# A change to a kernel

A Trainium2 kernel in Tile. Each change is traced through the code before it is run; then its result is given, and at the end why.

## The inputs

From the reference program:

~~~python
D_MODEL = 1024
BATCH = 1
SEQ = 512
DEPTH = 4
N_MIXERS = 3
EXPAND = 2
D_INNER = EXPAND * D_MODEL
CONF_KERNEL = 31
SHORT_KERNEL = 3
FOX_HEADS = 16
FOX_HEAD_DIM = D_INNER // FOX_HEADS
Q_BLOCK = 128
NORM_EPS = 1e-6
N_A = (DEPTH + 2) // 3
N_B = (DEPTH + 1) // 3
N_C = DEPTH // 3
kernel_name = "hybrid_conformer_fox_shortconv_trunk"
_drawn_inputs = setup_inputs
def setup_inputs(seed: int = 0) -> dict:
    key = jax.random.key(seed)
    ks = jax.random.split(key, 20)
    f32 = jnp.float32
    nrm = lambda k, shape, s: jax.random.normal(k, shape, f32) * s
    d, e, h = D_MODEL, D_INNER, FOX_HEADS
    return {
        "x": jax.random.normal(ks[0], (BATCH, SEQ, d), f32),
        "a_norm": 1.0 + nrm(ks[1], (N_A, d), 0.05),
        "a_w_in": nrm(ks[2], (N_A, d, 3 * e), d ** -0.5),
        "a_conv_w": nrm(ks[3], (N_A, CONF_KERNEL, e), CONF_KERNEL ** -0.5),
        "a_conv_b": nrm(ks[4], (N_A, e), 0.01),
        "a_ln_g": 1.0 + nrm(ks[5], (N_A, e), 0.05),
        "a_ln_b": nrm(ks[6], (N_A, e), 0.01),
        "a_w_out": nrm(ks[7], (N_A, e, d), e ** -0.5),
        "b_norm": 1.0 + nrm(ks[8], (N_B, d), 0.05),
        "b_w_in": nrm(ks[9], (N_B, d, 4 * e + h), d ** -0.5),
        "b_f_bias": 2.0 + nrm(ks[10], (N_B, h), 0.5),
        "b_q_norm": 1.0 + nrm(ks[11], (N_B, FOX_HEAD_DIM), 0.05),
        "b_k_norm": 1.0 + nrm(ks[12], (N_B, FOX_HEAD_DIM), 0.05),
        "b_w_out": nrm(ks[13], (N_B, e, d), e ** -0.5),
        "c_norm": 1.0 + nrm(ks[14], (N_C, d), 0.05),
        "c_w_in": nrm(ks[15], (N_C, d, 4 * e), d ** -0.5),
        "c_conv_w": nrm(ks[16], (N_C, SHORT_KERNEL, e), SHORT_KERNEL ** -0.5),
        "c_w_out": nrm(ks[17], (N_C, e, d), e ** -0.5),
    }
def setup_inputs(seed=0):
    import zlib
    import numpy as np
    out = dict(_drawn_inputs(seed))
    spreads = {}
    factors = {'a_conv_b': 4.901, 'a_ln_b': 8.0, 'b_q_norm': 4.501, 'b_k_norm': 5.144}
    for name, (base, spread) in spreads.items():
        noise = np.random.default_rng([zlib.crc32(name.encode()), seed]).standard_normal(out[name].shape)
        drawn = base * np.exp(spread * noise) if base else spread * noise
        out[name] = __import__('jax').numpy.asarray(drawn.astype(out[name].dtype))
    for name, factor in factors.items():
        out[name] = (out[name] * factor).astype(out[name].dtype)
    return out
~~~

## The kernel

This version passes the check below.

~~~python
import heapq
from contextlib import ExitStack
import numpy as np
import concourse.bass as bass
import concourse.tile as tile
from concourse import mybir
from concourse._compat import with_exitstack
from concourse.masks import make_identity
F32 = mybir.dt.float32
F32R = mybir.dt.float32r
AF = mybir.ActivationFunctionType
A = mybir.AluOpType
P = 128
T = 512
D = 1024
ND = D // P
E = 2048
NE = E // P
HD = 128
KC = 31
EPS = 1e-6
NEG = -1e30
LAYERS = ("A", "B", "C", "A")
LAG = 5
POOL_TAPS = 5
PE_TILES = (5, 10)
NL = (KC + 1) // 2
_VEC = {}
_n = 0
for _name, _w in (
    ("norm0", ND), ("norm1", ND), ("norm2", ND), ("norm3", ND),
    ("conv_w0", NE * KC), ("conv_w3", NE * KC),
    ("conv_b0", NE), ("conv_b3", NE),
    ("ln_g0", NE), ("ln_g3", NE), ("ln_b0", NE), ("ln_b3", NE),
    ("conv_bp0", 2 * len(PE_TILES)), ("conv_bp3", 2 * len(PE_TILES)),
    ("c_conv", NE * 3), ("q_norm", 1), ("k_norm", 1), ("f_bias", 1),
):
    _VEC[_name] = (_n, _w)
    _n += _w
NV = _n
def a_order():
    order = []
    for i in range(NE + LAG):
        if i < NE:
            order += [("val", i), ("gate", i)]
        if i >= LAG:
            order.append(("z", i - LAG))
    return order
def in_order(kind):
    if kind == "A":
        at = {"val": 0, "gate": NE, "z": 2 * NE}
        return [at[n] + i for n, i in a_order()]
    if kind == "B":
        return ["f"] + [n * NE + h for h in range(NE) for n in range(4)]
    return [n * NE + i for i in range(NE) for n in (0, 2, 1, 3)]
N_CHUNKS = sum(len(in_order(k)) + 16 for k in LAYERS)
class Weights:
    RAW, AHEAD = 3, 3
    def __init__(self, tc, pool, dram):
        self.nc, self.pool, self.dram = tc.nc, pool, dram
        self.raw, self.parts, self.at = {}, {}, 0
        self.n_load = self.n_split = 0
        self.lo_engines = None
    def _load(self):
        n = self.n_load
        t = self.pool.tile([P, 1024], F32, tag="w_raw", name=f"w_raw{n}", bufs=self.RAW)
        self.nc.sync.dma_start(t, self.dram[n])
        self.raw[n] = t
        self.n_load += 1
    def _split(self):
        n = self.n_split
        raw = self.raw.pop(n)
        hi = self.pool.tile([P, 1024], F32R, tag="w_hi", name=f"w_hi{n}", bufs=self.AHEAD + 1)
        lo = self.pool.tile([P, 1024], F32R, tag="w_lo", name=f"w_lo{n}", bufs=self.AHEAD + 1)
        self.nc.scalar.copy(hi, raw)
        self.lo_engines[n % len(self.lo_engines)].tensor_tensor(
            lo, raw, hi.bitcast(F32), A.subtract
        )
        self.parts[n] = (hi, lo)
        self.n_split += 1
    def load_ahead(self):
        while self.n_load < min(N_CHUNKS, self.n_split + self.RAW):
            self._load()
    def get(self):
        while self.n_split < min(N_CHUNKS, self.at + self.AHEAD + 1):
            self.load_ahead()
            self._split()
        self.load_ahead()
        p = self.parts.pop(self.at)
        self.at += 1
        return p
class Later:
    STEP = 8 * 0.216
    def __init__(self):
        self.now, self.n, self.todo = 0.0, 0, []
    def at(self, time, fn):
        heapq.heappush(self.todo, (time, self.n, fn))
        self.n += 1
    def after(self, steps, fn):
        self.at(self.now + (steps - 0.5) * self.STEP, fn)
    def step(self):
        self.now += self.STEP
        while self.todo and self.todo[0][0] <= self.now:
            heapq.heappop(self.todo)[2]()
    def drain(self):
        while self.todo:
            heapq.heappop(self.todo)[2]()
@with_exitstack
def trunk(ctx: ExitStack, tc: tile.TileContext, x, w, vec, pw, out):
    nc = tc.nc
    dve, act, pool, pe = nc.vector, nc.scalar, nc.gpsimd, nc.tensor
    keep = ctx.enter_context(tc.tile_pool(name="keep", bufs=1))
    big = ctx.enter_context(tc.tile_pool(name="big", bufs=1))
    stage = ctx.enter_context(tc.tile_pool(name="stage", bufs=1))
    ps = ctx.enter_context(tc.tile_pool(name="ps", bufs=1, space=bass.MemoryType.PSUM))
    scratch = ctx.enter_context(tc.tile_pool(name="scratch", bufs=1, space=bass.MemoryType.DRAM))
    PSUM_BUFS = {"mm": 3, "acc": 2, "tr": 2, "sum": 1}
    N_BIG = 69
    def psum(tag, name):
        return ps.tile([P, T], F32, tag=tag, name=name, bufs=PSUM_BUFS[tag])
    def slot(name, dt=F32):
        return big.tile([P, T], dt, tag="big", name=name, bufs=N_BIG)
    def small(name, n):
        return keep.tile([P, n], F32, name=name)
    vt = small("vt", NV)
    xs = [small(f"x{d}", T) for d in range(ND)]
    ws = Weights(tc, stage, w)
    ws.lo_engines = [pool]
    later = Later()
    n_norm = len(LAYERS) * ND
    nc.scalar.dma_start(vt[:, :n_norm], vec[:, :n_norm])
    ws.load_ahead()
    for d in range(ND):
        nc.scalar.dma_start(xs[d], x[d])
    nc.gpsimd.dma_start(vt[:, n_norm:], vec[:, n_norm:])
    def v(name, i=0, n=1):
        at, _ = _VEC[name]
        return vt[:, at + i : at + i + n]
    ones_d, ones_e, ones_h = small("ones_d", P), small("ones_e", P), small("ones_h", P)
    eps_t = small("eps_t", 1)
    pool.memset(ones_d, 1.0 / D)
    pool.memset(ones_e, 1.0 / E)
    pool.memset(ones_h, 1.0 / HD)
    pool.memset(eps_t, EPS)
    def split(src, name, lo_engine):
        hi, lo = slot(f"{name}_hi", F32R), slot(f"{name}_lo", F32R)
        act.copy(hi, src)
        lo_engine.tensor_tensor(lo, src, hi.bitcast(F32), A.subtract)
        return hi, lo
    def ln_exp():
        act.preload_act_table_set("natural_log_exp_and_others")
    def rsqrt(ms, dst, tmp):
        act.activation(dst, ms, AF.Ln, bias=eps_t, scale=1.0)
        act.activation(dst, dst, AF.Exp, scale=-0.5)
        dve.scalar_tensor_tensor(tmp, ms, EPS, dst, A.add, A.mult)
        dve.scalar_tensor_tensor(tmp, tmp, -0.5, dst, A.mult, A.mult)
        dve.scalar_tensor_tensor(dst, tmp, 1.5, dst, A.add, A.mult)
    def project(dst, h):
        hi, lo = ws.get()
        hh, hl = h
        for a, b in ((hi, hh), (hi, hl), (lo, hh)):
            for k in range(ND):
                pe.matmul(dst, a[:, k * P : (k + 1) * P], b[k],
                          start=a is hi and b is hh and k == 0, stop=a is lo and k == ND - 1)
            later.step()
    class Stream:
        def __init__(self, layer):
            self.layer = layer
            self.hh, self.hl = {}, {}
            self.ssq = slot(f"ssq{layer}")
            self.rstd = None
        def add(self, d):
            g = v(f"norm{self.layer}", d)
            a, b = slot(f"hh{self.layer}_{d}", F32R), slot(f"hl{self.layer}_{d}", F32R)
            act.activation(a, xs[d], AF.Copy, scale=g)
            dve.scalar_tensor_tensor(b, xs[d], g, a.bitcast(F32), A.mult, A.subtract)
            self.hh[d], self.hl[d] = a, b
            if d == 0:
                act.activation(self.ssq, xs[d], AF.Square)
            else:
                sq = slot("sq")
                act.activation(sq, xs[d], AF.Square)
                if d < ND - 1:
                    pool.tensor_tensor(self.ssq, self.ssq, sq, A.add)
                else:
                    self.last = sq
        def norm(self):
            ms = psum("sum", "ms")
            pe.matmul(ms, ones_d, self.ssq, start=True, stop=False)
            pe.matmul(ms, ones_d, self.last, start=False, stop=True)
            self.rstd = slot(f"rstd{self.layer}")
            ln_exp()
            rsqrt(ms, self.rstd, slot("nt"))
        def normalise(self):
            hh, hl = {}, {}
            for d in range(ND):
                f = slot("hn")
                dve.scalar_tensor_tensor(f, xs[d], v(f"norm{self.layer}", d), self.rstd,
                                         A.mult, A.mult)
                hh[d], hl[d] = split(f, f"hn{self.layer}_{d}", pool if d % 2 else dve)
            self.norm_parts = hh, hl
    def out_projection(layer, gh, gl, stages):
        last_layer = layer == len(LAYERS) - 1
        nxt = None if last_layer else Stream(layer + 1)
        half, pairs = ND // 2, NE // 2
        def make(stage, j):
            if 0 <= j < pairs and stage < len(stages):
                for k in (2 * j, 2 * j + 1):
                    stages[stage](k)
        def evac(d, acc):
            dve.tensor_tensor(xs[d], acc, xs[d], A.add)
            if last_layer:
                nc.sync.dma_start(out[d], xs[d])
            else:
                nxt.add(d)
        n = len(stages)
        for j in range(-n, 0):
            for s in range(n):
                make(s, j + n - s)
        accs = [psum("mm" if d < 3 else "tr", f"o{d}") for d in range(half)]
        for j in range(pairs):
            hi, lo = ws.get()
            for a, b in ((hi, gh), (hi, gl), (lo, gh)):
                for kk in range(2):
                    k = 2 * j + kk
                    for d in range(half):
                        c = kk * 512 + d * P
                        pe.matmul(accs[d], a[:, c : c + P], b[k],
                                  start=k == 0 and a is hi and b is gh,
                                  stop=k == NE - 1 and a is lo)
                later.step()
            for s in reversed(range(n)):
                make(s, j + n - s)
        for d in range(half):
            evac(d, accs[d])
        for d in range(half, ND):
            acc = psum("tr" if d == half else "mm", f"o{d}")
            for hf in range(2):
                hi, lo = ws.get()
                for a, b in ((hi, gh), (hi, gl), (lo, gh)):
                    for k in range(8):
                        pe.matmul(acc, a[:, k * P : (k + 1) * P], b[8 * hf + k],
                                  start=hf == 0 and k == 0 and a is hi and b is gh,
                                  stop=hf == 1 and k == 7 and a is lo)
                    later.step()
            evac(d, acc)
        return nxt
    def conformer(layer, st):
        ws.lo_engines = [pool]
        raw_ticks = 4
        def t_(tag, dt=F32):
            return slot(f"{tag}{layer}", dt)
        def cw(i, s):
            return v(f"conv_w{layer}", i * KC + KC - 1 - s)
        s1, s2, m0 = t_("s1"), t_("s2"), t_("m0")
        us, d2, sz, last = {}, {}, {}, []
        convs, shifted = [], set()
        def pool_part(i):
            u, pacc = us[i], t_("pacc")
            if 0 in d2:
                pool.tensor_copy(pacc[:, :1], m0[:, :1])
                first = 1
                shifted.add(i)
            else:
                pool.memset(pacc[:, :1], 0.0)
                act.activation(pacc[:, 1:], u[:, : T - 1], AF.Copy, scale=cw(i, 1))
                first = 2
            for s in range(first, POOL_TAPS + 1):
                p = t_("prod")
                act.activation(p[:, : T - s], u[:, : T - s], AF.Copy, scale=cw(i, s))
                base = m0 if s == 1 else pacc
                pool.tensor_tensor(pacc[:, s:], base[:, s:], p[:, : T - s], A.add)
            return pacc
        def conv(i, t):
            n_pool = 0 if i < 2 else POOL_TAPS
            pacc = []
            if n_pool:
                later.at(t, lambda: pacc.append(pool_part(i)))
            box = {"i": i, "ready": t + 2.2 * n_pool}
            def first():
                acc = box["acc"] = psum("acc" if i % 2 else "tr", f"cv{layer}_{i}")
                if pacc:
                    dve.scalar_tensor_tensor(acc, us[i], cw(i, 0), pacc[0], A.mult, A.add)
                else:
                    dve.tensor_scalar(acc, us[i], cw(i, 0), None, A.mult)
            def tap(s):
                acc = box["acc"]
                dve.scalar_tensor_tensor(acc[:, s:], us[i][:, : T - s], cw(i, s), acc[:, s:],
                                         A.mult, A.add)
            box["todo"] = [first] + [lambda s=s: tap(s) for s in range(n_pool + 1, KC)]
            convs.append(box)
        clock = {"dve": 0.0, "last": None}
        def run_taps(until):
            while convs and clock["dve"] < until:
                ready = [c for c in convs[:2] if c["ready"] <= max(clock["dve"], later.now - 1)]
                if not ready:
                    clock["dve"] += 0.5
                    continue
                c = ready[-1] if ready[0] is clock["last"] else ready[0]
                c["todo"].pop(0)()
                clock["dve"] += 0.65 if c is not clock["last"] else 0.78
                clock["last"] = c
                if not c["todo"]:
                    convs.remove(c)
                    later.at(clock["dve"] + 2.5, lambda c=c: finish(c["i"], c["acc"]))
        def conv_pe(i, t):
            n = PE_TILES.index(i)
            acc = psum("acc", f"cv{layer}_{i}")
            halves = []
            def phases():
                for g in range(2):
                    r = t_("phases")
                    pool.memset(r[:, : NL - 1], 0.0)
                    for ph in range(2):
                        act.copy(r[ph * 64 : ph * 64 + 64, NL - 1 : NL - 1 + T // 2],
                                 us[i][g * 64 : g * 64 + 64, ph::2])
                    halves.append(r)
            later.at(t, phases)
            jobs = []
            for g in range(2):
                for c in range(NL // 4):
                    m = t_("pw")
                    nc.sync.dma_start(m, pw[0 if layer == 0 else 1, n, g, c])
                    jobs += [(g, 4 * c + j, m[:, j * P : (j + 1) * P]) for j in range(4)]
            def some(k):
                for g, lag, m in jobs[k : k + 2]:
                    pe.matmul(acc[:, g * 256 : g * 256 + 256], m,
                              halves[g][:, NL - 1 - lag : NL - 1 - lag + T // 2],
                              start=lag == 0, stop=lag == NL - 1)
            for k in range(0, len(jobs), 2):
                later.at(t + 3 + 2.5 * (k // 2), lambda k=k: some(k))
            later.at(t + 5 + 2.5 * (len(jobs) // 2), lambda: finish(i, acc))
        def finish(i, acc):
            del us[i]
            d2[i] = t_(f"d{i}_")
            if i in PE_TILES:
                for g in range(2):
                    bias = v(f"conv_bp{layer}", 2 * PE_TILES.index(i) + g)
                    for ph in range(2):
                        rows = slice(ph * 64, ph * 64 + 64)
                        act.activation(d2[i][g * 64 : g * 64 + 64, ph::2],
                                       acc[rows, g * 256 : g * 256 + 256],
                                       AF.Identity, bias=bias[rows])
            else:
                act.activation(d2[i], acc, AF.Identity, bias=v(f"conv_b{layer}", i))
            if i == 0:
                mp = psum("sum", "m0p")
                pe.matmul(mp, ones_d, d2[0], start=True, stop=True)
                act.activation(m0, mp, AF.Copy, scale=-float(D) / P)
            if i not in shifted:
                pool.tensor_tensor(d2[i], d2[i], m0, A.add)
            if i == 0:
                pool.tensor_copy(s1, d2[i])
                act.activation(s2, d2[i], AF.Square)
                return
            sq = t_("sq")
            act.activation(sq, d2[i], AF.Square)
            if i < NE - 1:
                pool.tensor_tensor(s1, s1, d2[i], A.add)
                pool.tensor_tensor(s2, s2, sq, A.add)
            else:
                last.append(sq)
        def statistics():
            mp = psum("mm", "meanp")
            pe.matmul(mp, ones_e, s1, start=True, stop=False)
            pe.matmul(mp, ones_e, d2[NE - 1], start=False, stop=True)
            ep = psum("sum", "e2p")
            pe.matmul(ep, ones_e, s2, start=True, stop=False)
            pe.matmul(ep, ones_e, last[0], start=False, stop=True)
            mean, var, rstd = t_("mean"), t_("var"), t_("lnr")
            ln_exp()
            act.copy(mean, mp)
            dve.tensor_tensor(var, mp, mean, A.mult)
            dve.tensor_tensor(var, ep, var, A.subtract)
            rsqrt(var, rstd, t_("nt"))
            return mean, rstd
        def evac(name, i, acc, raw):
            if raw:
                f = t_("raw")
                clock["dve"] = max(clock["dve"], later.now) + 0.6
                dve.tensor_tensor(f, acc, st.rstd, A.mult)
                acc = f
            if name == "val":
                vals[i] = acc
            elif name == "gate":
                sg = t_("sg")
                act.activation(sg, acc, AF.Sigmoid)
                us[i] = t_("u")
                dve.tensor_tensor(us[i], vals.pop(i), sg, A.mult)
                clock["dve"] = max(clock["dve"], later.now + 0.7) + 0.6
                (conv_pe if i in PE_TILES else conv)(i, clock["dve"] + 0.3)
            else:
                sz[i] = t_(f"sz{i}_")
                act.activation(sz[i], acc, AF.Silu)
        vals = {}
        h = (st.hh, st.hl)
        def norm():
            st.norm()
            st.normalise()
            clock["dve"] = later.now + 12
        later.after(2, norm)
        order = a_order()
        held = 2
        for n, (name, i) in enumerate(order):
            if n == raw_ticks:
                h = st.norm_parts
            if n == len(order) - held:
                later.drain()
                run_taps(1e9)
                later.drain()
                mean, rstd = statistics()
            acc = psum("mm", f"{name}{layer}_{i}")
            project(acc, h)
            evac(name, i, acc, n < raw_ticks)
            run_taps(later.now + 4)
        gh, gl = {}, {}
        def centre(k):
            dve.tensor_tensor(d2[k], d2[k], mean, A.subtract)
            dve.tensor_tensor(d2[k], d2[k], rstd, A.mult)
        def gate(k):
            act.activation(d2[k], d2[k], AF.Silu, scale=v(f"ln_g{layer}", k),
                           bias=v(f"ln_b{layer}", k))
            pool.tensor_tensor(d2[k], d2[k], sz[k], A.mult)
        def parts(k):
            gh[k], gl[k] = split(d2[k], f"g{layer}_{k}", dve)
        return out_projection(layer, gh, gl, (centre, gate, parts))
    def attention(layer, st):
        ws.lo_engines = [pool]
        NB = T // P
        def t_(tag, dt=F32):
            return slot(f"{tag}{layer}", dt)
        ident, mask = small("ident", P), small("mask", P)
        gq, one = small("gq", 1), small("one", 1)
        ct = small("ct", NB * NE)
        stat = [(small(f"nmax{i}", NB), small(f"rsum{i}", NB)) for i in range(2)]
        make_identity(nc, ident)
        pool.memset(mask, 0.0)
        pool.affine_select(mask, mask, pattern=[[-1, P]], compare_op=A.is_ge, fill=NEG,
                           base=0, channel_multiplier=1)
        dve.tensor_scalar(gq, v("q_norm"), float(HD) ** -0.5, None, A.mult)
        pool.memset(one, 1.0)
        h_ = (st.hh, st.hl)
        cd = scratch.tile([NE, T], F32, name="cd")
        def forget(fp):
            ones_row = t_("ones_row")
            pool.memset(ones_row, 1.0)
            y, e, l, lp = t_("y"), t_("e"), t_("l"), t_("lp")
            dve.tensor_tensor(y, fp, st.rstd, A.mult)
            act.activation(e, y, AF.Abs, bias=v("f_bias"))
            act.activation(e, e, AF.Exp, scale=-1.0)
            act.preload_act_table_set("natural_log")
            act.activation(l, e, AF.Ln, bias=one)
            dve.tensor_scalar(lp, e, 1.0, 1.0, A.add, A.subtract)
            dve.tensor_tensor(e, e, lp, A.subtract)
            dve.tensor_tensor(l, l, e, A.add)
            dve.tensor_scalar(y, y, v("f_bias"), 0.0, A.add, A.min)
            dve.tensor_tensor(y, y, l, A.subtract)
            c = t_("c")
            dve.tensor_tensor_scan(c, ones_row, y, 0.0, A.mult, A.add)
            nc_ = t_("nc")
            dve.tensor_scalar(nc_, c, -1.0, None, A.mult)
            nc.sync.dma_start(cd, nc_[:NE, :])
            def transposed():
                ctp = psum("tr", "ctp")
                for j in range(NB):
                    pe.transpose(ctp[:, j * P : (j + 1) * P], c[:, j * P : (j + 1) * P], ident)
                for j in range(NB):
                    dve.tensor_copy(ct[:, j * NE : (j + 1) * NE], ctp[:, j * P : j * P + NE])
            later.after(3, transposed)
        gs, gh, gl = {}, {}, {}
        class Head:
            def __init__(self, h):
                self.h = h
                self.nmax, self.rsum = stat[h % 2]
                self.p, self.pt = {}, {}
            def tile(self, name, dt=F32):
                return t_(f"{name}{self.h}_", dt)
            def take(self, name):
                acc = psum("mm", f"{name}{self.h}")
                project(acc, h_)
                f = self.tile(f"{name}r")
                dve.tensor_tensor(f, acc, st.rstd, A.mult)
                setattr(self, name, f)
                return f
            def normalise(self, name, g):
                f = getattr(self, name)
                sq = self.tile("sq")
                act.activation(sq, f, AF.Square)
                def total():
                    ms = psum("sum", f"{name}s{self.h}")
                    pe.matmul(ms, ones_h, sq, start=True, stop=True)
                    r = self.tile("r")
                    rsqrt(ms, r, self.tile("nt"))
                    dve.scalar_tensor_tensor(f, f, g, r, A.mult, A.mult)
                    def parts():
                        setattr(self, name, split(f, f"{name}{self.h}", dve))
                    later.after(2, parts)
                later.after(2, total)
            def values(self):
                tp = psum("tr", f"vt{self.h}")
                for j in range(NB):
                    pe.transpose(tp[:, j * P : (j + 1) * P], self.v[:, j * P : (j + 1) * P], ident)
                self.v = split(tp, f"v{self.h}", dve)
            def logits(self, i):
                n = (i + 1) * P
                blk = slice(i * P, n)
                (qh, ql), (kh, kl) = self.q, self.k
                lp = psum("acc", f"lg{self.h}_{i}")
                for a, b in ((qh, kh), (qh, kl), (ql, kh)):
                    pe.matmul(lp[:, :n], a[:, blk], b[:, :n],
                              start=b is kh and a is qh, stop=a is ql)
                self.p[i] = self.tile(f"p{i}_")
                p = self.p[i][:, :n]
                at = i * NE + self.h
                dve.scalar_tensor_tensor(p, lp[:, :n], ct[:, at : at + 1], self.nc[:, :n],
                                         A.add, A.add)
                dve.tensor_tensor(p[:, i * P :], p[:, i * P :], mask, A.add)
                dve.tensor_reduce(self.nmax[:, i : i + 1], p, mybir.AxisListType.X, A.max,
                                  negate=True)
                act.activation(p, p, AF.Exp, bias=self.nmax[:, i : i + 1],
                               accum_out=self.rsum[:, i : i + 1])
            def scale(self):
                dve.reciprocal(self.rsum, self.rsum)
                for i in range(NB):
                    p = self.p[i][:, : (i + 1) * P]
                    dve.tensor_scalar(p, p, self.rsum[:, i : i + 1], None, A.mult)
            def transpose(self, j):
                n = (NB - j) * P
                tp = psum("tr", f"pt{self.h}_{j}")
                for i in range(j, NB):
                    pe.transpose(tp[:, (i - j) * P : (i - j + 1) * P],
                                 self.p[i][:, j * P : (j + 1) * P], ident)
                hi, lo = self.tile(f"pth{j}_", F32R), self.tile(f"ptl{j}_", F32R)
                act.copy(hi[:, :n], tp[:, :n])
                dve.tensor_tensor(lo[:, :n], tp[:, :n], hi[:, :n].bitcast(F32), A.subtract)
                self.pt[j] = hi, lo
            def mix(self):
                op = psum("sum", f"op{self.h}")
                for vp, tp in ((0, 0), (0, 1), (1, 0)):
                    for j in range(NB):
                        pe.matmul(op[:, j * P :], self.v[vp][:, j * P : (j + 1) * P],
                                  self.pt[j][tp][:, : (NB - j) * P],
                                  start=j == 0 and vp == tp == 0, stop=j == NB - 1 and vp == 1)
                gs[self.h] = self.z
                dve.tensor_tensor(self.z, op, self.z, A.mult)
            def run(self):
                self.nc = self.tile("nc")
                nc.sync.dma_start(self.nc, cd[self.h : self.h + 1, :].to_broadcast([P, T]))
                self.take("q")
                self.normalise("q", gq)
                self.take("k")
                self.normalise("k", v("k_norm"))
                self.take("v")
                later.after(2, self.values)
                z = self.take("z")
                act.activation(z, z, AF.Silu)
                ln_exp()
                later.after(1, lambda: self.logits(0))
                later.after(2, lambda: self.logits(1))
                later.after(3, lambda: self.logits(2))
                later.after(4, lambda: self.logits(3))
                later.after(5, self.scale)
                for j in range(NB):
                    later.after(6 + j, lambda j=j: self.transpose(j))
                later.after(10, self.mix)
        fp = psum("mm", "f")
        later.after(2, st.norm)
        project(fp, h_)
        forget(fp)
        ln_exp()
        for h in range(NE):
            Head(h).run()
        later.drain()
        def parts(k):
            gh[k], gl[k] = split(gs[k], f"g{layer}_{k}", dve)
        return out_projection(layer, gh, gl, (parts,))
    def short_conv(layer, st):
        ws.lo_engines = [pool, dve]
        def t_(tag, dt=F32):
            return slot(f"{tag}{layer}", dt)
        h = (st.hh, st.hl)
        gh, gl = {}, {}
        later.after(2, st.norm)
        for i in range(NE):
            up = psum("mm", f"u{i}")
            project(up, h)
            if i == 0:
                rstd2 = t_("rstd2")
                dve.tensor_tensor(rstd2, st.rstd, st.rstd, A.mult)
            u = t_("u")
            dve.tensor_tensor(u, up, rstd2, A.mult)
            cp = psum("mm", f"c{i}")
            project(cp, h)
            cu = t_("cu")
            dve.tensor_tensor(cu, cp, u, A.mult)
            acc, y = psum("acc", f"sc{i}"), t_("y")
            dve.tensor_scalar(acc, cu, v("c_conv", i * 3 + 2), None, A.mult)
            for s in (1, 2):
                dve.scalar_tensor_tensor(acc[:, s:], cu[:, : T - s], v("c_conv", i * 3 + 2 - s),
                                         acc[:, s:], A.mult, A.add)
            dve.tensor_tensor(y, acc, st.rstd, A.mult)
            bp = psum("mm", f"b{i}")
            project(bp, h)
            dve.tensor_tensor(y, bp, y, A.mult)
            zp = psum("mm", f"z{i}")
            project(zp, h)
            z = t_("z")
            dve.tensor_tensor(z, zp, st.rstd, A.mult)
            act.activation(z, z, AF.Silu)
            def gated(i=i, y=y, z=z):
                pool.tensor_tensor(y, y, z, A.mult)
                gh[i], gl[i] = split(y, f"g{layer}_{i}", dve)
            later.after(2, gated)
        later.drain()
        return out_projection(layer, gh, gl, ())
    st = Stream(0)
    for d in range(ND):
        st.add(d)
    mixers = {"A": conformer, "B": attention, "C": short_conv}
    for layer, kind in enumerate(LAYERS):
        st = mixers[kind](layer, st)
def _chunks_in(w, kind):
    w = np.asarray(w)
    out = []
    for n in in_order(kind):
        if n == "f":
            t = np.zeros((D, P), w.dtype)
            t[:, :NE] = w[:, 4 * E :]
        else:
            t = w[:, n * P : (n + 1) * P]
        out.append(t.reshape(ND, P, P).transpose(1, 0, 2).reshape(P, 1024))
    return out
def _chunks_out(w):
    w = np.asarray(w).reshape(NE, P, D)
    out = []
    for j in range(NE // 2):
        out.append(w[2 * j : 2 * j + 2, :, :512].transpose(1, 0, 2).reshape(P, 1024))
    for d in range(ND // 2, ND):
        for hf in range(2):
            out.append(w[8 * hf : 8 * hf + 8, :, d * P : (d + 1) * P]
                       .transpose(1, 0, 2).reshape(P, 1024))
    return out
def _two_phase(w):
    w = np.asarray(w)
    m = np.zeros((2, NL, 2, 64, 2, 64), w.dtype)
    c = np.arange(64)
    for g in range(2):
        for l in range(NL):
            for pi in range(2):
                for po in range(2):
                    s = 2 * l + po - pi
                    if 0 <= s < KC:
                        m[g, l, pi, c, po, c] = w[KC - 1 - s, g * 64 : g * 64 + 64]
    return m.reshape(2, 4, 4, P, P).transpose(0, 1, 3, 2, 4).reshape(2, 4, P, 4 * P)
def _columns(a):
    a = np.asarray(a)
    n = a.shape[0] // P
    return a.reshape(n, P, -1).transpose(1, 0, 2).reshape(P, -1)
def kernel(**inputs):
    import concourse.bacc as bacc
    from concourse.bass_utils import run_bass_kernel_spmd
    g = {n: np.asarray(a) for n, a in inputs.items()}
    chunks = []
    norms = []
    count = {"A": 0, "B": 0, "C": 0}
    for kind in LAYERS:
        j = count[kind]
        count[kind] += 1
        n = kind.lower()
        chunks += _chunks_in(g[f"{n}_w_in"][j], kind) + _chunks_out(g[f"{n}_w_out"][j])
        norms.append(g[f"{n}_norm"][j])
    f_bias = np.zeros((P,), g["b_f_bias"].dtype)
    f_bias[:NE] = g["b_f_bias"][0]
    vec = {f"norm{i}": _columns(a) for i, a in enumerate(norms)}
    for j, layer in enumerate((0, 3)):
        vec[f"conv_w{layer}"] = _columns(g["a_conv_w"][j].T)
        vec[f"conv_b{layer}"] = _columns(g["a_conv_b"][j])
        vec[f"ln_g{layer}"] = _columns(g["a_ln_g"][j])
        vec[f"ln_b{layer}"] = _columns(g["a_ln_b"][j])
        bias = np.asarray(g["a_conv_b"][j]).reshape(NE, 2, 1, 64).repeat(2, axis=2)
        vec[f"conv_bp{layer}"] = bias[list(PE_TILES)].reshape(-1, P).T
    vec["c_conv"] = _columns(g["c_conv_w"][0].T)
    vec["q_norm"] = g["b_q_norm"][0][:, None]
    vec["k_norm"] = g["b_k_norm"][0][:, None]
    vec["f_bias"] = f_bias[:, None]
    arrays = {
        "x": np.ascontiguousarray(g["x"][0].T.reshape(ND, P, T)),
        "w": np.ascontiguousarray(np.stack(chunks)),
        "vec": np.ascontiguousarray(np.concatenate([vec[n] for n in _VEC], axis=1)),
        "pw": np.stack([[_two_phase(g["a_conv_w"][j][:, i * P : (i + 1) * P])
                         for i in PE_TILES] for j in range(2)]),
    }
    nc = bacc.Bacc("TRN2", target_bir_lowering=False, num_devices=1)
    args = [
        nc.dram_tensor(n, a.shape, mybir.dt.from_np(a.dtype), kind="ExternalInput").ap()
        for n, a in arrays.items()
    ]
    args.append(nc.dram_tensor("out", (ND, P, T), F32, kind="ExternalOutput").ap())
    with tile.TileContext(nc) as tc:
        with tc.manual_schedule():
            trunk(tc, *args)
    r = run_bass_kernel_spmd(nc, [arrays], core_ids=[0])
    y = r.results[0]["out"]
    return np.ascontiguousarray(y.reshape(D, T).T)[None]
~~~

## The check

Each version is built for the chip and then run in the instruction-level simulator with its race detector on. The run must end, and the outputs must be finite and agree with the reference within bounds. A version can fail by a data race, a semaphore race, a deadlock, NaN or inf, wrong values, a read of memory that it has not written, or a refusal by the build. The simulator fills memory that was never written with NaN and refuses most reads of bytes that still belong to an earlier tile. Tile gives a tile its slot at its first write; tiles of one tag take their slots in the order in which the code first writes them, while other ready work may be reordered; a deadlock over slots is found when the kernel is built. The race detector takes semaphore waits and drains, with what follows from them, as order. Queue order serves between TensorE's matmuls and transposes, except in the row-tile case below; on another engine it does not order a compute instruction's write after an earlier compute instruction's read, whatever the distance. It also counts as data races, when nothing orders them, two engines on one PSUM bank and 32-partition quadrant, reads included; two matmuls from different row tiles of one tiling mode into one bank and quadrant; and two Pool instructions in which different Q7 cores both read or both write the same 16 partitions, the cores being counted from each operand's start partition. A wait on an engine's compute instruction covers its earlier compute instructions. Most reads of SBUF or PSUM bytes last written under another tensor's name are refused, padding included.

## Change 1, to the kernel above

~~~diff
--- before.py
+++ after.py
@@ -21,7 +21,7 @@
 EPS = 1e-6
 NEG = -1e30
 LAYERS = ("A", "B", "C", "A")
-LAG = 5
+LAG = 9
 POOL_TAPS = 5
 PE_TILES = (5, 10)
 NL = (KC + 1) // 2
@@ -278,7 +278,7 @@
                 later.at(t, lambda: pacc.append(pool_part(i)))
             box = {"i": i, "ready": t + 2.2 * n_pool}
             def first():
-                acc = box["acc"] = psum("acc" if i % 2 else "tr", f"cv{layer}_{i}")
+                acc = box["acc"] = bank(i)
                 if pacc:
                     dve.scalar_tensor_tensor(acc, us[i], cw(i, 0), pacc[0], A.mult, A.add)
                 else:
@@ -290,9 +290,14 @@
             box["todo"] = [first] + [lambda s=s: tap(s) for s in range(n_pool + 1, KC)]
             convs.append(box)
         clock = {"dve": 0.0, "last": None}
+        free, tag_of = ["acc", "tr", "acc", "tr"], {}
+        def bank(i):
+            tag_of[i] = free.pop()
+            return psum(tag_of[i], f"cv{layer}_{i}")
         def run_taps(until):
             while convs and clock["dve"] < until:
-                ready = [c for c in convs[:2] if c["ready"] <= max(clock["dve"], later.now - 1)]
+                ready = [c for c in convs[:2] if c["ready"] <= max(clock["dve"], later.now - 1)
+                         and ("acc" in c or free)]
                 if not ready:
                     clock["dve"] += 0.5
                     continue
@@ -305,8 +310,7 @@
                     later.at(clock["dve"] + 2.5, lambda c=c: finish(c["i"], c["acc"]))
         def conv_pe(i, t):
             n = PE_TILES.index(i)
-            acc = psum("acc", f"cv{layer}_{i}")
-            halves = []
+            halves, acc = [], []
             def phases():
                 for g in range(2):
                     r = t_("phases")
@@ -323,15 +327,18 @@
                     nc.sync.dma_start(m, pw[0 if layer == 0 else 1, n, g, c])
                     jobs += [(g, 4 * c + j, m[:, j * P : (j + 1) * P]) for j in range(4)]
             def some(k):
+                if not k:
+                    acc.append(bank(i))
                 for g, lag, m in jobs[k : k + 2]:
-                    pe.matmul(acc[:, g * 256 : g * 256 + 256], m,
+                    pe.matmul(acc[0][:, g * 256 : g * 256 + 256], m,
                               halves[g][:, NL - 1 - lag : NL - 1 - lag + T // 2],
                               start=lag == 0, stop=lag == NL - 1)
             for k in range(0, len(jobs), 2):
                 later.at(t + 3 + 2.5 * (k // 2), lambda k=k: some(k))
-            later.at(t + 5 + 2.5 * (len(jobs) // 2), lambda: finish(i, acc))
+            later.at(t + 5 + 2.5 * (len(jobs) // 2), lambda: finish(i, acc[0]))
         def finish(i, acc):
             del us[i]
+            free.append(tag_of.pop(i))
             d2[i] = t_(f"d{i}_")
             if i in PE_TILES:
                 for g in range(2):
@@ -405,8 +412,9 @@
             if n == raw_ticks:
                 h = st.norm_parts
             if n == len(order) - held:
-                later.drain()
-                run_taps(1e9)
+                while convs:
+                    later.drain()
+                    run_taps(clock["dve"] + 2)
                 later.drain()
                 mean, rstd = statistics()
             acc = psum("mm", f"{name}{layer}_{i}")
~~~

### Trace

1. Hunks in order.
- `LAG = 9`: `a_order()` puts z(i-9) after gate i. It touches the host's chunk order, the device's project order and the lifetimes of `sz`, `us` and `pacc` in tag "big" (69 slots).
- `first()` takes `bank(i)` in place of parity. Tags "acc" and "tr", 2 PSUM banks each.
- `free = ["acc","tr","acc","tr"]`, `tag_of` and `bank` are new, and `run_taps` asks `"acc" in c or free`.
- `conv_pe` takes its bank in `some(0)`. `finish` returns the tag.
- The drain before `statistics()` becomes a loop.

2. Chunk order. `in_order("A")` calls `a_order()`, and `conformer` walks `order = a_order()`. Host and device move together. The count stays 48: pairs for i = 0..15 and z for i = 9..24. The first four entries remain val0, gate0, val1, gate1, so `raw_ticks = 4` still covers them. The last two are z14 and z15, so no gate comes after `statistics()`.

3. Can `free.pop()` meet an empty list? In `run_taps` a box without "acc" is ready only if `free` is non-empty, and one box pops per trip. `some(0)` has no such guard: `acc.append(bank(i))`. The clocks must be run by hand.
   - A project is 3 steps of 1.728, so tick n ends at N = 5.184(n+1).
   - At a gate `clock["dve"]` becomes about N+1.3, then taps run to N+4: 5 taps at 0.65. Any other tick gives 8.
   - t = N+1.6 for gate i.

4. First trips.
   - `norm` runs at 3.456 and sets the clock to 15.456. Gate 0 gives conv 0 t = 17.56, and gate 1 gives conv 1 t = 22.34. Conv 0 pops "tr", conv 1 pops "acc"; `free` = [acc, tr].
   - After tick 3 the taps are conv 0: 5, conv 1: 2. After tick 4: 9 and 6. After tick 10: 29 and 25, of 31 each.
   - Tick 11 (gate 5, N = 62.2): conv 0 ends at 66.1, `finish(0)` is set for 68.6. Conv 1 stands at 28.
   - PE conv 5 has t = 63.8, so `some(0)` is due at 66.8 and runs at step 67.39. No third DVE conv has begun, so `free` = [acc, tr] and it pops "tr".

5. Middle trip.
   - Tick 12: conv 2 pops "acc"; `free` is empty. Conv 1 ends at 70.66. Conv 3 is ready but `free` is empty, so the guard leaves conv 2 alone.
   - Tick 13: `finish(0)` returns "tr" at 69.12, and conv 3 pops it. `finish(1)` returns "acc" at 74.3.
   - Conv 2 ends at 106.9 in tick 19, and conv 4 pops "acc". `free` is empty again.
   - PE conv 5 finishes at 108.81 (step 108.86) and returns "tr". `finish(2)` returns "acc" at 110.6, and conv 6 takes that. `finish(3)` returns "tr" at 115.8: `free` = [tr, tr].
   - PE conv 10: N = 119.2, t = 120.8, `some(0)` due at 123.8 and run at 124.4. Conv 4 has about 11 of its 26 taps and conv 6 about 7, so neither ends near there. The pop finds two tags.

   Only 5 and 10 are in `PE_TILES`, so later pops are all guarded. In layer 3 `norm` again sets `clock["dve"] = later.now + 12` after two steps, so the relative times repeat.

6. Does each tag stay within two live tiles in code order? Each tag appears twice in `free`. `finish` appends the tag before it emits its `act.activation` reads of `acc`, but no bank can be taken inside `finish`, so those reads come before the next owner's first write in the code. Tile's release then waits for all accessors. An owner that ends out of order does not matter, since the released slot is what the next tile takes. No slot wait points at later code.

7. PSUM state of the late PE bank. `start=lag == 0` clears bits over the bank. The g=0 group runs all 16 lags before g=1 starts, since `jobs` is built g outermost, so g=1's clearing meets a finished group. The Trainium skill's PSUM page says only bits, not data, are cleared, so the first half stands. Every column 0..511 is written before `finish` at t+45; the last `some` is at t+40.5. DVE accumulators begin with a full-width write in `first()`. Tiles live at the same time hold distinct banks, so two engines meet within one tile, where Tile orders them, or when a slot is reused, where the release waits for all accessors.

8. Does `finish(0)` still precede every use of `m0` and `s1`? Conv 0 ends at 66.1, conv 1 at 70.7 and PE 5 at 108.8; heap times keep that order. `pool_part` for 2, 3 and 4 runs before d2[0] exists and takes the memset branch, so `finish` adds `m0`. For 6, t = 74.2 is past `finish(0)`, so it is in `shifted`. Each conv adds `m0` exactly once.

9. `pacc` before `first()`: ready is t+11, while the DVE clock leads `later.now` by under 5. The `pool_part` at t has therefore run by then, or been drained.

10. The final loop. `later.drain()` runs every pending `finish`, which refills `free`; `run_taps(clock["dve"] + 2)` then has two boxes at most, or adds 0.5 until ready. Clock grows every trip, so `convs` empties. The following `later.drain()` emits the last `finish`, so `d2[15]` and `last[0]` exist at `statistics()`. Convs ending in another order only reorder sums.

11. Slots of "big".
   - Around tick 22: 16 normalised parts, s1, s2, m0, five d2, six u, about four pacc, eight pw, two phases, two sz: 46.
   - Around gate 15: 16 + 3 + 10 d2 + 6 u + 4 pacc + 6 sz = 45.
   - At the drain: 16 + 3 + about 16 d2 or u, 14 sz and 2 pacc: 51.
   - A few of prod, sq or sg come on top. The total stays under 69, and the larger LAG makes z later, so sz is fewer in the middle.

12. Names and operands. `bank`, `free` and `tag_of` are bound before any call reaches them; `tag_of.pop(i)` is met once per conv. No instruction changes engine or memory type.

13. Weighing. No fault survived. The riskiest new access is the unguarded pop in `some(0)`; at 67.4 and 124.4 the list holds two tags, because `finish` has run `free.append(tag_of.pop(i))` for the earlier pair or the next pair has not begun. Left-over risk lies in hand-run clocks and slot behaviour. The forecast is that the check is met.

Verdict before the run: it passes the check (chance of passing: 87 in 100).

### Result

The version passed the check.

## Why change 1 passed

A near version deadlocked:

~~~text
DeadlockException: Deadlock detected!
Tile cv0_3_814 (needed by I-815, InstTensorScalarPtr from kernel.py::283) is waiting for a slot of tag 'acc' of pool 'ps' (bufs=2); all of that tag's slots are held by cv0_1_383, cv0_5_743.
Tile w_raw21_940 (needed by I-941, InstDMACopy from kernel.py::67) is waiting for a slot of tag 'w_raw' of pool 'stage' (bufs=3); all of that tag's slots are held by w_raw18_770, w_raw19_821, w_raw20_873.
Tile val0_8_979 (needed by I-986, InstMatmult from kernel.py::163) is waiting for a slot of tag 'mm' of pool 'ps' (bufs=3); all of that tag's slots are held by gate0_7_935, val0_6_765, val0_7_868.
[cut]
~~~

From that version to this one (the hunks that bear on the fault; one other is left out):

~~~diff
--- before.py
+++ after.py
@@ -279,5 +279,5 @@
             box = {"i": i, "ready": t + 2.2 * n_pool}
             def first():
-                acc = box["acc"] = psum("acc" if i % 2 else "tr", f"cv{layer}_{i}")
+                acc = box["acc"] = bank(i)
                 if pacc:
                     dve.scalar_tensor_tensor(acc, us[i], cw(i, 0), pacc[0], A.mult, A.add)
@@ -291,7 +291,12 @@
             convs.append(box)
         clock = {"dve": 0.0, "last": None}
+        free, tag_of = ["acc", "tr", "acc", "tr"], {}
+        def bank(i):
+            tag_of[i] = free.pop()
+            return psum(tag_of[i], f"cv{layer}_{i}")
         def run_taps(until):
             while convs and clock["dve"] < until:
-                ready = [c for c in convs[:2] if c["ready"] <= max(clock["dve"], later.now - 1)]
+                ready = [c for c in convs[:2] if c["ready"] <= max(clock["dve"], later.now - 1)
+                         and ("acc" in c or free)]
                 if not ready:
                     clock["dve"] += 0.5
@@ -306,6 +311,5 @@
         def conv_pe(i, t):
             n = PE_TILES.index(i)
-            acc = psum("acc", f"cv{layer}_{i}")
-            halves = []
+            halves, acc = [], []
             def phases():
                 for g in range(2):
@@ -324,13 +328,16 @@
                     jobs += [(g, 4 * c + j, m[:, j * P : (j + 1) * P]) for j in range(4)]
             def some(k):
+                if not k:
+                    acc.append(bank(i))
                 for g, lag, m in jobs[k : k + 2]:
-                    pe.matmul(acc[:, g * 256 : g * 256 + 256], m,
+                    pe.matmul(acc[0][:, g * 256 : g * 256 + 256], m,
                               halves[g][:, NL - 1 - lag : NL - 1 - lag + T // 2],
                               start=lag == 0, stop=lag == NL - 1)
             for k in range(0, len(jobs), 2):
                 later.at(t + 3 + 2.5 * (k // 2), lambda k=k: some(k))
-            later.at(t + 5 + 2.5 * (len(jobs) // 2), lambda: finish(i, acc))
+            later.at(t + 5 + 2.5 * (len(jobs) // 2), lambda: finish(i, acc[0]))
         def finish(i, acc):
             del us[i]
+            free.append(tag_of.pop(i))
             d2[i] = t_(f"d{i}_")
             if i in PE_TILES:
~~~

Most fragile is the first write of conv 3. Hand count: conv 1's last tap is issued at 70.66, so `finish(1)` is due at 73.16 and emitted at step 74.30. In the near version `first()` of conv 3 is emitted earlier, at the end of tick 12, with fixed tag "acc". The message shows both "acc" slots held by cv0_1 and cv0_5; PE conv 5 took its one in `some(0)` at 67.39.

That wait pointed at later code. With `LAG = 9` tick 13 is already gate 6, so its `us[i]` multiply stands on DVE behind the blocked write. `d2[1]` shares tag "big" and comes after u6 in first-write order, so `finish(1)` likely could not free cv0_1. The message is cut and does not print this link. The full w_raw and mm tags are likely consequences. With `LAG = 5`, ticks 12 and 13 are z0 and val6, so `finish(1)` preceded gate 6's u.

Now, once the four tags that `free` starts with are taken, `bank(i)` pops a tag only after `free.append(tag_of.pop(i))`, and `and ("acc" in c or free)` holds conv 3 back: at tick 12 `free` is empty, so it takes "tr" after `finish(0)`. Deciding rule, from the code and Tile's slot order: a bank's new owner is written only after code that emits the old owner's release.

On a chip. No chip run of this version is shown, and a pass in the simulator leaves that open.

The trace in hindsight. The forecast was right. Steps 5 and 6 decided it: tags popped against finishes, and "No slot wait points at later code"; step 1 quoted the guard, and step 3 applied it. The recount of steps 4 and 5 agrees, through conv 2's end at 106.9 and two "tr" tags at 124.4.

False, without effect on the outcome:
- Step 3, "Any other tick gives 8": ticks 0 and 1 give none, tick 2 gives 3, and gate tick 3 gives 4, not 5. Its "t = N+1.6 for gate i" fails for gate 0, whose t is 17.56, as step 4 has it.
- Step 9, "the DVE clock leads `later.now` by under 5": at the end of tick 0 it is 16.06 against 5.18, though no conv with `pacc` is ready then.

The trace did not see the link through first-write order in "big", which likely closed the near version's cycle. The result settles its doubts about hand-run clocks and slots.

To carry over. When a change moves the point at which tiles of a small PSUM tag are first written, list for each first write the current holders and check that every needed release is emitted earlier in the code or does not depend on work behind that write, also following first-write order in the tags which the releasing code itself uses.
